# A change to a kernel

A Trainium2 kernel in Tile. Each change is traced through the code before it is run; then its result is given, and at the end why.

## The inputs

From the reference program:

~~~python
D_MODEL = 2048
BATCH = 1
SEQ = 256
DEPTH = 2
N_A_LAYERS = DEPTH // 2
N_B_LAYERS = DEPTH - N_A_LAYERS
MEM_LEN = 256
MEM_HEADS = 4
MEM_HEAD_DIM = 128
MEM_WIDTH = MEM_HEADS * MEM_HEAD_DIM
MIX_WIDTH = D_MODEL
POOL_WIDTH = MIX_WIDTH - MEM_WIDTH
POOL_WINDOWS = (2, 4, 8, 16)
N_POOL_GROUPS = len(POOL_WINDOWS)
POOL_GROUP = POOL_WIDTH // N_POOL_GROUPS
DIFF_HEAD_DIM = 64
DIFF_V_DIM = 2 * DIFF_HEAD_DIM
DIFF_HEADS = POOL_WIDTH // DIFF_V_DIM
DIFF_QK_WIDTH = DIFF_HEADS * DIFF_HEAD_DIM
DIFF_V_WIDTH = DIFF_HEADS * DIFF_V_DIM
KV_WIDTH = 2 * DIFF_QK_WIDTH + DIFF_V_WIDTH
ROPE_THETA = 500000.0
ROPE_DIM = DIFF_HEAD_DIM // 4
D_FF = 4 * D_MODEL
Q_BLOCK = 128
EPS = 1e-6
NEG_INF = -1e30
kernel_name = 'yoco_pool_diffattn_memory_hybrid'
_drawn_inputs = setup_inputs
def setup_inputs(seed: int = 0) -> dict:
    key = jax.random.key(seed)
    ks = jax.random.split(key, 20)
    f32 = jnp.float32
    def nrm(k, shape, scale):
        return jax.random.normal(k, shape, f32) * scale
    def gain(k, shape, noise=0.02):
        return 1.0 + noise * jax.random.normal(k, shape, f32)
    return {
        'x': nrm(ks[0], (BATCH, SEQ, D_MODEL), 1.0),
        'mem': nrm(ks[1], (BATCH, MEM_LEN, D_MODEL), 1.0),
        'mix_norm': gain(ks[2], (DEPTH, D_MODEL)),
        'w_in': nrm(ks[3], (DEPTH, D_MODEL, MIX_WIDTH), D_MODEL ** -0.5),
        'w_out': nrm(ks[4], (DEPTH, MIX_WIDTH, D_MODEL), 0.5 * MIX_WIDTH ** -0.5),
        'mem_norm': gain(ks[5], (DEPTH, D_MODEL)),
        'w_mem_kv': nrm(ks[6], (DEPTH, D_MODEL, 2 * MEM_WIDTH), D_MODEL ** -0.5),
        'mem_q_norm': gain(ks[7], (DEPTH, MEM_HEAD_DIM)),
        'mem_k_norm': gain(ks[8], (DEPTH, MEM_HEAD_DIM)),
        'ffn_norm': gain(ks[9], (DEPTH, D_MODEL)),
        'w_ff1': nrm(ks[10], (DEPTH, D_MODEL, D_FF), D_MODEL ** -0.5),
        'w_ff2': nrm(ks[11], (DEPTH, D_FF, D_MODEL), 0.5 * D_FF ** -0.5),
        'pool_w': nrm(ks[12], (N_A_LAYERS, N_POOL_GROUPS, POOL_GROUP, POOL_GROUP), POOL_GROUP ** -0.5),
        'pool_scale': gain(ks[13], (N_A_LAYERS, POOL_WIDTH), 0.1),
        'kv_norm': gain(ks[14], (D_MODEL,)),
        'w_kv': nrm(ks[15], (D_MODEL, KV_WIDTH), D_MODEL ** -0.5),
        'k_norm': gain(ks[16], (DIFF_HEAD_DIM,)),
        'q_norm': gain(ks[17], (N_B_LAYERS, DIFF_HEAD_DIM)),
        'diff_lambda': nrm(ks[18], (N_B_LAYERS, 4, DIFF_HEAD_DIM), 0.1),
        'subln_norm': gain(ks[19], (N_B_LAYERS, DIFF_V_DIM)),
    }
def setup_inputs(seed=0):
    import zlib
    import numpy as np
    out = dict(_drawn_inputs(seed))
    spreads = {}
    factors = {'mix_norm': 6.318,
     'mem_norm': 8.0,
     'mem_q_norm': 8.0,
     'mem_k_norm': 8.0,
     'ffn_norm': 3.539,
     'kv_norm': 8.0,
     'k_norm': 8.0,
     'q_norm': 8.0,
     'subln_norm': 8.0}
    for name, (base, spread) in spreads.items():
        noise = np.random.default_rng([zlib.crc32(name.encode()), seed]).standard_normal(out[name].shape)
        drawn = base * np.exp(spread * noise) if base else spread * noise
        out[name] = __import__('jax').numpy.asarray(drawn.astype(out[name].dtype))
    for name, factor in factors.items():
        out[name] = (out[name] * factor).astype(out[name].dtype)
    return out
~~~

## The kernel

This version passes the check below. Parts that the changes do not touch are left out, as marked.

~~~python
import math
from contextlib import ExitStack
import numpy as np
import concourse.bass as bass
import concourse.tile as tile
from concourse import mybir
from concourse._compat import with_exitstack
F32 = mybir.dt.float32
F32R = mybir.dt.float32r
BF16 = mybir.dt.bfloat16
AF = mybir.ActivationFunctionType
ALU = mybir.AluOpType
AX = mybir.AxisListType
PSUM = bass.MemoryType.PSUM
P = 128
T = 256
NK = 16
HEADS = 12
EPS = 1e-6
LAM_INIT = 0.8 - 0.6 * math.exp(-0.3)
NH = 725
NBLK = 5800
SLOTS, AHEAD, LOADS, KOFF, RAWS = 6, 3, 3, 2, 4
LAG = 4
DOWN = 36
CN = 0.5 ** (1.0 / 3.0)
LNC = math.log(CN)
G_MIX, G_MEM, G_FFN, G_KV = 0, 32, 64, 96
G_PS, G_MQ, G_MK, G_QN, G_KN, G_SUB = 112, 124, 126, 128, 129, 130
G_QR, G_KR = 131, 163
NPAR = 195
C_ID, C_MASK, C_COS, C_SIN, C_INV = 0, 128, 256, 288, 320
NCST = 336
NLAM = 256
WIN = (2, 4, 8, 16)
class Nothing:
    def _same(self, *a, **k):
        return self
    __call__ = __getattr__ = __getitem__ = __enter__ = _same
    __add__ = __radd__ = __sub__ = __rsub__ = __mul__ = __rmul__ = __floordiv__ = __neg__ = _same
    def __exit__(self, *a):
        return False
class Plan:
    def __init__(self):
        self.entries = []
        self.npos = 0
        self.jobs = []
        self.slabs = []
        self.whole = set()
    def close(self):
# ... lines 51 to 63 left out
        for p in prep:
# ... lines 65 to 70 left out
            self.need[p] = len(self.loads) - 1
        rows = sorted(self.loads, key=lambda r: r[0] == "N" and 8 * r[1] + 8 > self.npos)
        self.row = {r: h for h, r in enumerate(rows)}
        of = {}
# ... lines 75 to 79 left out
        for r in rows:
            self.order += of[r[1]] if r[0] == "N" else self.slabs[r[1]][r[2]]
class Feed:
    def __init__(self, tc, wst, wpool, rows, plan, dry):
        self.tc, self.nc, self.wst, self.wpool, self.rows = tc, tc.nc, wst, wpool, rows
# ... lines 85 to 88 left out
        self.raw = {}
        self.split = {}
        self.rows_whole = False
        self.extra = None
        if not dry:
            self.hi = wpool.tile([P, SLOTS * 512], F32R, name="hi_ring")
            self.lo = wpool.tile([P, SLOTS * 512], F32R, name="lo_ring")
            self.busy = [False] * (SLOTS + 2)
            self.at = 0
    def load(self, upto):
        while self.lp < min(upto, len(self.plan.loads)):
# ... lines 100 to 102 left out
            if r[0] == "N":
                n = min(1024, (self.plan.npos - 8 * r[1]) * P)
                t = self.wpool.tile([P, 1024], F32, tag="raw", bufs=RAWS, name=f"raw{h}")
            else:
                t = self.rows.tile([P, 1024], F32, tag="rows", bufs=3, name=f"slab{h}")
            step = 512 if self.lp == 0 else 1024
            for c in range(0, n, step):
                m = min(step, n - c)
# ... lines 111 to 113 left out
    def _slots(self, n):
        total = SLOTS + 2 if self.extra else SLOTS
        a = self.at
        if a < SLOTS < a + n:
# ... lines 118 to 120 left out
        if any(self.busy[a : a + n]):
            return None
        for i in range(a, a + n):
            self.busy[i] = True
        self.at = a + n
        return a
    def _split(self, job, src, n):
        a = self._slots(n)
        if a is None:
            return False
        if a < SLOTS:
            hi, lo = self.hi[:, a * 512 : (a + n) * 512], self.lo[:, a * 512 : (a + n) * 512]
        else:
            c = (a - SLOTS) * 512
            hi, lo = (self.extra[:, b + c : b + c + n * 512] for b in (0, 1024))
        cast = self.nc.scalar.copy(hi, src)
        if self.pp < 2:
            self.tc.keep_in_program_order(cast)
# ... lines 139 to 172 left out
    def fill(self, job):
        i = self.plan.where[job]
        while self.pp < min(i + 1 + AHEAD, len(self.plan.prep)):
            if not self._prepare(self.plan.prep[self.pp]):
                assert self.pp > i
                break
            self.pp += 1
    def free(self, job):
        for i in self.split.pop(job)[2]:
            self.busy[i] = False
    def skip(self, what):
        if self.dry:
            self.plan.entries.append(what)
        self.pos += what[4]
# ... lines 187 to 204 left out
    def block(self, what):
        hi, lo = self.quad(what)
        s = slice(self.pos % 4 * P, self.pos % 4 * P + P)
        return hi[:, s], lo[:, s]
    def used(self, n=1):
        self.pos += n
        if self.dry:
            self.plan.npos = self.pos
        elif (self.pos - 1) // 8 in self.plan.whole:
            if self.pos % 8 == 0:
                self.free(("R", self.pos // 8 - 1))
        elif self.pos % 4 == 0:
            self.free(("N", self.pos // 4 - 1))
    def slab(self, rows):
        if self.dry:
            self.plan.slabs.append(rows)
        self.slab_no += 1
        return self.slab_no - 1
    def job(self, n, j):
        job = ("S", n, j)
        if self.dry:
            self.plan.jobs.append(job)
            return Nothing(), Nothing()
        self.fill(job)
        return self.split[job][:2]
    def job_used(self, n, j):
        if not self.dry:
            self.free(("S", n, j))
# ... lines 233 to 252 left out
def trunk(ctx: ExitStack, tc: tile.TileContext, *args):
    plan = Plan()
    none = Nothing()
    program(none, none, plan, True, *[none] * len(args))
    plan.close()
    program(ctx, tc, plan, False, *args)
    return plan.order
def program(ctx, tc, plan, dry, xT, memT, par, lam, cst, wst, yT):
    nc = tc.nc
    cp = ctx.enter_context(tc.tile_pool(name="cp", bufs=1))
    sp = ctx.enter_context(tc.tile_pool(name="sp", bufs=1))
    wp = ctx.enter_context(tc.tile_pool(name="wp", bufs=1))
    tp = ctx.enter_context(tc.tile_pool(name="tp", bufs=1))
    vp = ctx.enter_context(tc.tile_pool(name="vp", bufs=1))
    pp = ctx.enter_context(tc.tile_pool(name="pp", bufs=1, space=PSUM))
# ... lines 268 to 272 left out
    def at(d, fn, rank=0):
        pend.setdefault(now[0] + d, []).append((rank, fn))
    def tick():
        now[0] += 1
        for _, fn in sorted(pend.pop(now[0], []), key=lambda r: r[0]):
            fn()
    def flush():
        while pend:
            tick()
    def vt(name):
        return vp.tile([P, T], F32, tag="v", bufs=6, name=name)
    def bk(tag, name, shape=(P, 512)):
        return pp.tile(list(shape), F32, tag=tag, bufs=1, name=name)
    turnm = [0]
    def mmt(name):
        turnm[0] += 1
        return bk(f"m{(turnm[0] - 1) % 3}", name)
    def stt(out, a, s, b, op0, op1, **kw):
        nc.vector.scalar_tensor_tensor(out=out, in0=a, scalar=s, in1=b, op0=op0, op1=op1, **kw)
    param = cp.tile([P, NPAR], F32, name="param")
    const = cp.tile([P, NCST - P], F32, name="const")
    memraw = sp.tile([P, NK, T], F32, tag="S1", name="memraw")
    resid = sp.tile([P, NK, T], F32, name="resid")
    gmem = cp.tile([P, NK], F32, name="gmem")
    nc.scalar.dma_start(gmem, par[:, G_MEM : G_MEM + NK])
    def load_mem(k, n):
        nc.sync.dma_start(memraw[:, k : k + n, :], memT[:, k : k + n, :])
    def load_x(k, n):
        nc.sync.dma_start(resid[:, k : k + n, :], xT[:, k : k + n, :])
# ... lines 302 to 314 left out
    load_mem(5, 2)
    ident = const[:, C_ID : C_ID + P]
    ones_d = cp.tile([P, P], F32, name="ones_d")
    ones_h = cp.tile([P, 2], F32, name="ones_h")
    eps = cp.tile([P, 1], F32, name="eps")
    lnc = cp.tile([P, 1], F32, name="lnc")
    nc.vector.memset(ones_d, 1.0 / 2048)
    ones_r = cp.tile([P, P], F32R, name="ones_r")
# ... lines 323 to 326 left out
    warm = pp.tile([P, P], F32, tag="st", bufs=1, name="warm")
    for _ in range(9):
        nc.tensor.matmul(warm, ones_d, ones_d, start=True, stop=True)
    def gcol(c):
        return param[:, c : c + 1]
    def rsqrt(out, mean):
        l = vt("rs_l")
        nc.scalar.activation(l, mean, AF.Ln, bias=eps)
        h = vt("rs_h")
        nc.scalar.activation(h, l, AF.Exp, bias=lnc, scale=-0.5)
        t = vt("rs_t")
        nc.scalar.activation(t, h, AF.Square)
        t2 = vt("rs_t2")
        stt(t2, mean, EPS, t, ALU.add, ALU.mult)
        stt(out, t2, 3.0 * CN * CN, h, ALU.subtract, ALU.mult, reverse0=True)
    def rough(lns, n):
        w = [cp.tile([P, 16], F32, tag="w8", bufs=8, name="rc")[:, :n] for _ in range(2)]
        for c, v, kw in lns:
            nc.scalar.activation(w[0][:, c], v, AF.Ln, **kw)
        nc.scalar.activation(w[1], w[0], AF.Exp, bias=lnc, scale=-0.5)
        return w[1]
    def rsqrt_cols(out, v, h=None):
        n = v.shape[-1]
        if h is None:
            h = rough([(slice(0, n), v, {})], n)
        w = [cp.tile([P, 16], F32, tag="w8", bufs=8, name="rc")[:, :n] for _ in range(2)]
        nc.vector.tensor_mul(w[0], h, h)
        nc.vector.tensor_mul(w[1], w[0], v)
        stt(out, w[1], 3.0 * CN * CN, h, ALU.subtract, ALU.mult, reverse0=True)
    def stat(name):
        return pp.tile([P, T], F32, tag="st", bufs=1, name=name)
    def split_gain(dst, src, g):
        nc.scalar.activation(dst[:, 0:T], src, AF.Copy, scale=g)
        stt(dst[:, T : 2 * T], src, g, dst[:, 0:T].bitcast(F32), ALU.mult, ALU.subtract)
    def split_plain(dst, src):
        nc.scalar.copy(dst[:, 0:T], src)
        nc.vector.tensor_sub(dst[:, T : 2 * T], src, dst[:, 0:T].bitcast(F32))
    def a_part(ps, w, l, n, ks, xs, first=True, last=True):
        ks = list(ks)
        i = 0
        while i < len(ks):
            two = []
            for k in ks[i : i + (1 if feed.pos % 2 else 2)]:
                two.append((i, k, *feed.block((w, l, k, n, 1))))
                feed.used()
# ... lines 372 to 381 left out
    def c_tile(ps, w, l, n, ks, xs):
        for i, k in enumerate(ks):
            hi, lo = feed.block((w, l, k, n, 1))
            nc.tensor.matmul(ps[:, 0:T], hi, xs[:, k, 0:T], start=i == 0, stop=False)
            nc.tensor.matmul(ps[:, 0:T], hi, xs[:, k, T : 2 * T], start=False, stop=False)
            nc.tensor.matmul(ps[:, 0:T], lo, xs[:, k, 0:T], start=False, stop=i == len(ks) - 1)
            feed.used()
            if feed.pos % 4 == 0:
                tick()
    def wide_step(ps, what, xs, k, i=None, w_first=False):
        i = k if i is None else i
        hi, lo = feed.quad(what)
        xh, xl = ([xs[:, k, o + t * P : o + t * P + P] for t in range(2)] for o in (0, T))
        steps = [(t, j) for t in range(2) for j in range(3)]
        if w_first:
            steps.sort(key=lambda s: s[1] == 2)
        for t, j in steps:
            a, b = ((xh[t], hi), (xl[t], hi), (xh[t], lo))[j]
# ... lines 400 to 404 left out
    def b_tile(ps, w, l, c, xs, ks=range(NK)):
        for i, k in enumerate(ks):
            wide_step(ps, (w, l, k, c, 4), xs, k, i)
    def rstd_from(name):
        st = stat("st_" + name)
        parts = tp.tile([P, 2, T], F32R, tag="rowsq", bufs=1, name="parts")
        split_plain(parts.rearrange("p a t -> p (a t)"), acc[name])
        for i in range(2):
            nc.tensor.matmul(st, ones_r, parts[:, i, :], start=i == 0, stop=i == 1)
        r = vp.tile([P, T], F32, tag="r_" + name, name="r_" + name)
        rsqrt(r, st)
        return r
    def columns(name):
        st = stat("tc_" + name)
        for i in range(2):
            nc.tensor.matmul(
                st[:, 2 * i : 2 * i + 2], acc[name][:, i * P : i * P + P], ones_d[:, 0:2],
                start=True, stop=True,
            )
        v = cp.tile([P, 2], F32, tag="m2", bufs=12, name="cv")
        nc.vector.tensor_scalar_add(v, st[:, 0:4].rearrange("p (a b) -> p a b", b=2)[:, :, 0], EPS)
        col = cp.tile([P, 2], F32, tag="c_" + name, name="c_" + name)
        rsqrt_cols(col, v)
        col2 = cp.tile([P, 2], F32, tag="d_" + name, name="d_" + name)
        nc.vector.tensor_mul(col2, col, col)
        return col, col2
    def key_rows(ps, cols, d):
        n = 512 // d
        raw = tp.tile([P, 2, 512], F32, tag="rows", bufs=3, name="krow")
        v = vp.tile([P, 2, n], F32, tag="w16", bufs=6, name="kv")
        for t in range(2):
            nc.scalar.activation(raw[:, t, :], ps[t], AF.Copy, scale=cols[0][:, t : t + 1])
            sq = tp.tile([P, 512], F32, tag="rowsq", bufs=1, name="ksq")
# ... lines 438 to 443 left out
        y = vp.tile([P, 2 * n], F32, tag="w16", bufs=6, name="ky")
# ... lines 445 to 448 left out
            nc.vector.tensor_mul(rows, rows, yb)
        return raw
    def query_rows(ps, cols, d):
        raw = tp.tile([P, 2, 512], F32, tag="rows", bufs=3, name="qrow")
        n = 512 // d
        v = vp.tile([P, 2 * n], F32, tag="w16", bufs=6, name="qv")
        for t in range(2):
            nc.scalar.copy(raw[:, t, :], ps[t])
            sq = tp.tile([P, 512], F32, tag="rowsq", bufs=1, name="qsq")
            nc.scalar.activation(sq, raw[:, t, :], AF.Square, scale=d ** -0.5)
            nc.vector.tensor_reduce(
                out=v[:, n * t : n * t + n], in_=sq.rearrange("p (h d) -> p h d", d=d),
                axis=AX.X, op=ALU.add,
            )
            nc.vector.tensor_scalar(
                out=v[:, n * t : n * t + n], in0=v[:, n * t : n * t + n],
                scalar1=cols[1][:, t : t + 1], scalar2=EPS, op0=ALU.mult, op1=ALU.add,
            )
        return raw, v
    def query_scale(v, cols):
        n = v.shape[-1] // 2
        y = vp.tile([P, 2 * n], F32, tag="y16", bufs=3, name="qy")
        rsqrt_cols(y, v)
        for t in range(2):
            nc.vector.tensor_scalar_mul(
                y[:, n * t : n * t + n], y[:, n * t : n * t + n], cols[0][:, t : t + 1]
            )
        return y
    def rope(raw, tabs):
        rows = raw.rearrange("p t (h d) -> p t h d", d=64)
        c, s = (x.rearrange("p (t d) -> p t d", t=2).unsqueeze(2) for x in tabs)
        a = cp.tile([P, 2, 8, 16], F32, tag="rope_a", bufs=1, name="ra")
        b = vp.tile([P, 2, 8, 16], F32, tag="rope_b", bufs=1, name="rb")
        nc.vector.tensor_mul(a, rows[:, :, :, 0:16], c.to_broadcast([P, 2, 8, 16]))
        nc.vector.tensor_mul(
            b[:, :, :, 0:8], rows[:, :, :, 8:16], s[:, :, :, 0:8].to_broadcast([P, 2, 8, 8])
        )
        nc.vector.tensor_mul(
            b[:, :, :, 8:16], rows[:, :, :, 0:8], s[:, :, :, 8:16].to_broadcast([P, 2, 8, 8])
        )
        nc.vector.tensor_add(rows[:, :, :, 0:16], a, b)
    def rope_tables(g, name):
        tabs = []
        for i, c in enumerate((C_COS, C_SIN)):
            t = cp.tile([P, 32], F32, name=f"{name}{i}")
            gb = param[:, g + 16 * i : g + 16 * i + 16].unsqueeze(1).to_broadcast([P, 2, 16])
            nc.vector.tensor_mul(
                t.rearrange("p (a b) -> p a b", a=2),
                const[:, c - P : c - P + 32].rearrange("p (a b) -> p a b", a=2), gb,
            )
            tabs.append(t)
        return tabs
    def turned(raw, i, tag):
        t4 = bk(tag, "tr", (P, 2, T))
        for c in range(2):
            for t in range(2):
                nc.tensor.transpose(
                    t4[:, c, t * P : t * P + P], raw[:, t, (i + c) * P : (i + c) * P + P], ident
                )
        return t4
    def turn_rows(raw, i, dst, g, tag=None):
        nc.scalar.activation(dst, turned(raw, i, tag or ("o" if i else "t")), AF.Copy, scale=g)
    held = {}
    def mem_query(src, gq, cols):
        q = vt("mq")
        sq = vt("mq_sq")
        nc.scalar.activation(sq, src, AF.Square)
        nc.scalar.activation(q, src, AF.Copy, scale=gq)
        y = cp.tile([P, 2], F32, tag="m2", bufs=12, name="mq_y")
        def stats():
            st = held["t"][:, 384:388]
            for t in range(2):
                nc.tensor.matmul(
                    st[:, 2 * t : 2 * t + 2], sq[:, t * P : t * P + P], ones_h,
                    start=True, stop=True,
                )
            v2 = cp.tile([P, 2], F32, tag="m2", bufs=12, name="mq_v")
            nc.vector.tensor_mul(v2, st.rearrange("p (a b) -> p a b", b=2)[:, :, 0], cols[1])
            nc.vector.tensor_scalar_add(v2, v2, EPS)
            def scale():
                rsqrt_cols(y, v2)
                nc.vector.tensor_mul(y, y, cols[0])
            at(1, scale)
        at(2, stats, 2)
        return q, y
    def mem_head(q, y, k, v, e, pT, out, lag, tag):
        def scores():
            s = bk(tag, "ms", (P, 2, T))
            for t in range(2):
                nc.tensor.matmul(s[:, t, :], q[:, t * P : t * P + P], k, start=True, stop=True)
            m = cp.tile([P, 2], F32, tag="m2", bufs=12, name="mm_max")
            nc.vector.tensor_reduce(out=m, in_=s, axis=AX.X, op=ALU.max, negate=True)
            nc.vector.tensor_mul(m, m, y)
            z = cp.tile([P, 2], F32, tag="m2", bufs=12, name="mm_sum")
            for t in range(2):
                nc.scalar.activation(
                    e[:, t, :], s[:, t, :], AF.Exp, bias=m[:, t : t + 1], scale=y[:, t : t + 1],
                    accum_out=z[:, t : t + 1],
                )
            def norm():
                zr = cp.tile([P, 2], F32, tag="m2", bufs=12, name="mm_rec")
                nc.vector.reciprocal(zr, z)
                for t in range(2):
                    nc.vector.tensor_scalar_mul(e[:, t, :], e[:, t, :], zr[:, t : t + 1])
            at(2, norm)
        def turn():
            t4 = bk("t", "mt", (P, 2, T))
            for mb in range(2):
                for t in range(2):
                    nc.tensor.transpose(
                        t4[:, mb, t * P : t * P + P], e[:, t, mb * P : mb * P + P], ident
                    )
            nc.scalar.copy(pT, t4)
        def pv():
            o = bk("o", "mo", (P, T))
            for mb in range(2):
                nc.tensor.matmul(o, v(mb), pT[:, mb, :], start=mb == 0, stop=mb == 1)
            nc.scalar.copy(out[:, 0:T], o)
            nc.vector.tensor_sub(out[:, T : 2 * T], o, out[:, 0:T].bitcast(F32))
        at(lag, scores, 3)
        at(lag + 4, turn, 2)
        at(lag + 8, pv, 1)
    def mem_gain(l):
        g = cp.tile([P, 1], F32, tag=f"mqg{l}", name=f"mqg{l}")
        nc.vector.tensor_scalar_mul(g, gcol(G_MQ + l), 128.0 ** -0.5)
        return g
    def add_square(key, src, first, act=False):
        if first:
            acc[key] = vp.tile([P, T], F32, tag="acc", bufs=1, name="acc")
            nc.gpsimd.tensor_mul(acc[key], src, src)
            return
        sq = vt("psq")
        if act:
            nc.scalar.activation(sq, src, AF.Square)
        else:
            nc.gpsimd.tensor_mul(sq, src, src)
        nc.gpsimd.tensor_add(acc[key], acc[key], sq)
    def later_square(n):
        if n == 0:
            acc["x"] = vp.tile([P, T], F32, tag="acc", bufs=1, name="acc")
            nc.scalar.activation(acc["x"], resid[:, 0, :], AF.Square)
            return
        sq = vt("later")
        nc.scalar.activation(sq, resid[:, n, :], AF.Square)
        nc.vector.tensor_add(acc["x"], acc["x"], sq)
    def resid_add(ps, n):
        nc.vector.tensor_add(resid[:, n, :], resid[:, n, :], ps[:, 0:T])
        nc.vector.tensor_add(resid[:, n, :], resid[:, n, :], ps[:, T : 2 * T])
    def resid_done(n, splits, square=True):
        for dst, g in splits:
            split_gain(dst[:, n, :], resid[:, n, :], gcol(g + n))
        if square:
            add_square("x", resid[:, n, :], n == 0)
    def ffn(l, xs, tags, done):
        ZS, SS = 22, 5
        za = sp.tile([P, NK, 512], F32R, tag=tags[0], name=f"za{l}")
        zb = sp.tile([P, NK, 512], F32R, tag=tags[1], name=f"zb{l}")
        room = sp.tile([P, 4096], F32, tag="big", name=f"room{l}")
        feed.extra = None if dry else sp.tile([P, 2048], F32R, tag="half", name=f"slot{l}")
# ... lines 608 to 616 left out
        def zs(j, n=1):
            s = j % ZS
            t, s = (za, s) if s < NK else (zb, s - NK)
            return t[:, s : s + n, :]
        def z(j):
            return zs(j)[:, 0, :]
        def sit(i):
            s = ZS - NK + 2 * (i % SS)
            return zb[:, s : s + 2, :].rearrange("p a c -> p (a c)")
        def both(i):
            return pairs[i % 3].rearrange("p (a c) -> p a c", a=2)
        def convert(i, late):
# ... lines 629 to 631 left out
            a11, a21, s3, s4, a12, a22, _, s2 = (part[:, c, :] for c in range(8))
            sums = pairs[i % 3].rearrange("p (a c) -> p a c", a=2)[:, :, T : 2 * T]
            def add():
                nc.vector.tensor_add(u, u, v)
            def relu():
                stt(u, u, 0.0, r[0].unsqueeze(1).to_broadcast([P, 2, T]), ALU.max, ALU.mult)
            def square():
                nc.scalar.activation(u, u, AF.Square)
            def high():
                assert dry or (2 * i < ZS or downs[0] >= 8 * ((2 * i + 1 - ZS) // NK + 1)), i
                nc.scalar.copy(zs(2 * i, 2)[:, :, 0:T], u)
            def low():
                whole[0] = 2 * i + 2
                zz = zs(2 * i, 2)
                nc.vector.tensor_sub(zz[:, :, T : 2 * T], u, zz[:, :, 0:T].bitcast(F32))
            def combine():
                nc.vector.tensor_sub(s3, a21, a11)
                nc.vector.tensor_add(
                    part[:, 6:8, :], a22.unsqueeze(1).to_broadcast([P, 2, P]), part[:, 1:3, :]
                )
                nc.vector.tensor_sub(s4, a12, s2)
            def sums_high():
                assert dry or ran[0] > i - SS, i
                nc.scalar.copy(sit(i)[:, 0:512].rearrange("p (a c) -> p a c", a=2), sums)
            def sums_low():
                h, l = (sit(i)[:, c : c + 512].rearrange("p (a c) -> p a c", a=2) for c in (0, 512))
                nc.vector.tensor_sub(l, sums, h.bitcast(F32))
                made[0] = i
            steps = (add, relu, square, high, low, combine, sums_high, sums_low)
# ... lines 661 to 677 left out
        def up_tile(j, ps):
            narrow(ps, "w_ff1", j, list(range(NK)), lambda k: xs[:, k, :])
            if not r:
                r.append(rstd_from("x"))
            nc.scalar.copy(pairs[j // 2 % 3][:, 512 * (j % 2) : 512 * (j % 2) + 512], ps)
            if j % 2:
                convert(j // 2, (1, 1, 2, 2, 3, 4, 5, 6) if j == 63 else (1, 2, 3, 4, 6, 7, 8, 10))
        def down_tile(q, n, ps):
            ks = list(range(q * NK, q * NK + NK))
# ... lines 687 to 701 left out
            downs[0] += 1
            nc.scalar.copy(dout, ps)
            def add():
                nc.vector.tensor_add(resid[:, n, :], resid[:, n, :], dout[:, 0:T])
                nc.vector.tensor_add(resid[:, n, :], resid[:, n, :], dout[:, T : 2 * T])
                if q == 3:
                    done(n)
            at(1, add)
        def bank():
            return pp.tile([P, 512], F32, tag="st", bufs=1, name="x_bank")
        def slab_jobs(i):
# ... lines 713 to 715 left out
            def plain(c, t):
                zk = z(2 * i + c)
                return zk[:, t * P : t * P + P], zk[:, T + t * P : T + t * P + P]
            def summed(c):
                return sit(i)[:, c * P : c * P + P], sit(i)[:, 512 + c * P : 512 + c * P + P]
            sides = (
                ((0, lambda: plain(0, 0)), (1, lambda: plain(1, 0))),
                ((2, lambda: summed(2)),),
                ((3, lambda: summed(3)), (4, lambda: summed(1))),
                ((5, lambda: summed(0)), (6, lambda: plain(1, 1))),
            )
            def run(j):
                assert dry or made[0] >= i, i
                hi, lo = feed.job(n, j)
                for c, (p, a) in enumerate(sides[j]):
                    s = slice(512 * c, 512 * c + 512)
                    (ah, al), ps = a(), banks[p]
                    nc.tensor.matmul(ps, al, hi[:, s], start=i == 0, stop=False)
                    nc.tensor.matmul(ps, ah, hi[:, s], start=False, stop=False)
                    nc.tensor.matmul(ps, ah, lo[:, s], start=False, stop=i == 31)
                feed.job_used(n, j)
                if j == 3:
                    ran[0] = i + 1
            return run
        def open_banks():
            ms = [f"m{(turnm[0] + i) % 3}" for i in range(3)]
            for p, tag in enumerate((*ms, "n0", "n1", "o", "t")):
                banks.append(bk(tag, f"p{p}"))
        def finish_banks():
            p1, p2, p5, p6, p3, p7, p4 = banks
            low = tp.tile([P, 2, 512], F32, tag="rows", bufs=3, name="c_a")
            upp = tp.tile([P, 2, 512], F32, tag="rows", bufs=3, name="c_b")
            c11, c12 = upp[:, 0, :], upp[:, 1, :]
            u, v = low[:, 0, :], low[:, 1, :]
            add, sub = nc.vector.tensor_add, nc.vector.tensor_sub
            nc.scalar.copy(u, p1)
            nc.scalar.copy(v, p5)
            add(c11, u, p2)
            add(u, u, p6)
# ... lines 755 to 759 left out
            def turn(h):
                c = 8 + 2 * h
                t4 = pp.tile([P, 2, T], F32, tag="t", bufs=1, name="ct")
                for e in range(2):
                    n = (2 * h + e) // 4
                    w = (2 * h + e) % 4 * P
                    for t, side in enumerate((upp, low)):
                        nc.tensor.transpose(t4[:, e, t * P : t * P + P], side[:, n, w : w + P], ident)
                nc.vector.tensor_add(resid[:, c : c + 2, :], resid[:, c : c + 2, :], t4)
                done(c)
                done(c + 1)
            for h in range(4):
                at(8 + h, lambda h=h: turn(h))
        tiles = [("f", j) for j in range(NK)]
        for q in range(3):
            n = 0
            for j in range(NK):
                tiles.append(("f", NK * q + NK + j))
                for _ in range((0, 2, 2, 1, 1, 1, 1)[j] if j < 7 else 0):
                    tiles.append(("d", q, n))
                    n += 1
# ... lines 781 to 784 left out
        def go(part):
            for t in part:
                for i, j in gaps.get(t, ()):
# ... lines 788 to 794 left out
                    if (i, j) == (31, 3):
                        finish_banks()
                        banks.append(None)
                if t >= len(tiles) - 3:
                    feed.extra = None
                ps = mmt("ff") if len(banks) != 7 else bank()
                if tiles[t][0] == "f":
                    up_tile(tiles[t][1], ps)
                else:
                    down_tile(*tiles[t][1:], ps)
        go(range(ups))
        def last():
            go(range(ups, len(tiles)))
            feed.rows_whole = False
        return last
    big = sp.tile([P, 4096], F32, tag="big", name="big0")
    half = sp.tile([P, 2048], F32, tag="half", name="half0")
# ... lines 812 to 823 left out
    mems = sp.tile([P, NK, 512], F32R, tag="S0", name="mems0")
    xs = sp.tile([P, NK, 512], F32R, tag="S2", name="xs0")
    def mem_chunk(k):
        split_gain(mems[:, k, :], memraw[:, k, :], gmem[:, k : k + 1])
    def x_chunk(k):
        split_gain(xs[:, k, :], resid[:, k, :], gcol(G_MIX + k))
    def two_squares(key, src, k):
        two = src[:, k : k + 2, :].rearrange("p a t -> p (a t)")
        if k == 0:
            acc[key] = tp.tile([P, 2 * T], F32, tag="acc2", bufs=1, name="acc2")
            nc.scalar.activation(acc[key], two, AF.Square)
            return
        sq = tp.tile([P, 512], F32, tag="rowsq", bufs=1, name="sq2")
        nc.scalar.activation(sq, two, AF.Square)
        nc.vector.tensor_add(acc[key], acc[key], sq)
        if k == NK - 2:
            both, acc[key] = acc[key], vp.tile([P, T], F32, tag="acc", bufs=1, name="acc")
            nc.vector.tensor_add(acc[key], both[:, 0:T], both[:, T : 2 * T])
    mem_chunk(0)
    kps = [mmt("mk0") for _ in range(2)]
    vps = [bk(f"n{i}", "mv0") for i in range(2)]
    mem_c = []
    for k in range(NK):
# ... lines 847 to 866 left out
    for i in range(2):
        at(8, lambda i=i: turn_rows(mrow, 2 * i, mk[:, 2 * i : 2 * i + 2, :], gcol(G_MK)))
    mv = tp.tile([P, 2, 512], F32, tag="rows", bufs=3, name="mv0")
    for t in range(2):
        nc.scalar.activation(mv[:, t, :], vps[t], AF.Copy, scale=mem_c[0][:, t : t + 1])
    cat = sp.tile([P, NK, 512], F32R, tag="S0", name="cat0")
# ... lines 873 to 875 left out
    ld = cp.tile([P, 2], F32, tag="m2", bufs=12, name="ld")
# ... lines 877 to 880 left out
    le = cp.tile([P, 2], F32, tag="m2", bufs=12, name="le")
    nc.scalar.activation(le, ld, AF.Exp)
    nlam = cp.tile([P, 1], F32, name="nlam")
# ... lines 884 to 886 left out
    x_r, x_c = [], []
    ps = [mmt("mq0"), bk("o", "mq0")]
    for k in range(NK):
        if 1 <= k < 7:
# ... lines 891 to 899 left out
    mq0 = tp.tile([P, 4, T], F32, tag="rows", bufs=3, name="mq0")
    for i in range(2):
        at(4, lambda i=i: turn_rows(rows0, 2 * i, mq0[:, 2 * i : 2 * i + 2, :], mqg0))
    for h in range(4):
        mem_head(
            mq0[:, h, :], y0.rearrange("p (t h) -> p t h", t=2)[:, :, h], mk[:, h, :],
            lambda mb, h=h: mv[:, mb, h * P : h * P + P], ebuf[h % 2], pTb, cat[:, 12 + h, :],
            6 + 4 * h, f"n{h % 2}",
        )
    pooled = sp.tile([P, 12, 512], F32R, tag="S1", name="pooled")
    def group_u(g):
        up = ups[g % 2]
        for c in range(3):
            ps = mmt("u")
            a_part(ps, "w_in", 0, 3 * g + c, range(NK), xs)
            low = vt("u_c")
            nc.scalar.copy(low, ps[:, T : 2 * T])
            nc.vector.tensor_add(low, ps[:, 0:T], low)
            nc.vector.tensor_mul(up[:, c, 16:], low, x_r[0])
# ... lines 919 to 927 left out
        for i, (o, a, b) in enumerate(steps):
            at(i + 1, lambda o=o, a=a, b=b: nc.vector.tensor_add(o, a, b))
        res = sbs[(g + 1) % 2][:, :, 16:]
        def mean():
            stt(res, cur[:, :, 16:], 1.0 / w, up[:, :, 16:], ALU.mult, ALU.subtract)
            inv = const[:, C_INV - P : C_INV - P + w].unsqueeze(1).to_broadcast([P, 3, w])
            nc.vector.tensor_mul(res[:, :, 0:w], cur[:, :, 16 : 16 + w], inv)
            nc.vector.tensor_sub(res[:, :, 0:w], res[:, :, 0:w], up[:, :, 16 : 16 + w])
        at(g + 2, mean)
        for c in range(3):
            at(g + 3 + c, lambda c=c: split_plain(pooled[:, 3 * g + c, :], res[:, c, :]))
    def group_w(g):
        for n in range(3):
            ps = bk(("n0", "n1", "o")[n], "pw")
            for i in range(3):
                hi, lo = feed.block(("pool_w", g, i, n, 1))
# ... lines 944 to 951 left out
    def out_tiles(l, cat, lead, ks, fx, between):
# ... lines 953 to 957 left out
        for n in range(NK):
            if n < 3:
                ps = first[n]
                a_part(ps, "w_out", l, n, ks, cat, first=False)
            else:
                ps = mmt("wo")
                a_part(ps, "w_out", l, n, sum(lead, []) + ks, cat)
# ... lines 965 to 973 left out
    def last_group():
        group_w(0)
        flush()
    fx = sp.tile([P, NK, 512], F32R, tag="S2", name="fx0")
    lead0 = [9, 10, 11, 6, 7, 8, 3, 4, 5, 12, 13, 14, 15]
    out_tiles(0, cat, [lead0], [0, 1, 2], fx, last_group)
    feed.skip(("w_ff1", 0, 0, 0, 4))
    down = ffn(0, fx, ("S1", "S0"), lambda n: None)
    mraw = {}
    def mem_again(p):
        mraw[p] = wp.tile([P, 4, T], F32, tag="raw", bufs=RAWS, name="memraw1")
        nc.sync.dma_start(mraw[p], memT[:, 4 * p : 4 * p + 4, :])
    def mem_ring(k):
        if k == 0:
            mraw["ring"] = sp.tile([P, 4, 512], F32R, tag="half", name="mring")
        split_gain(mraw["ring"][:, k % 4, :], mraw[k // 4][:, k % 4, :], gcol(G_MEM + 16 + k))
    at(DOWN - 14, lambda: mem_again(0))
    for k in range(3):
        at(DOWN - 3 + k, lambda k=k: mem_ring(k))
    at(DOWN - 2, lambda: mem_again(1))
    down()
    x_kv = sp.tile([P, NK, 512], F32R, tag="S2", name="x_kv")
    for n in range(NK):
        at(2 + n, lambda n=n: resid_done(n, [(x_kv, G_KV)], False))
        at(18 + n // 2, lambda n=n: later_square(n))
    x_mx = sp.tile([P, NK, 512], F32R, tag="S0", name="x_mx")
    for n in range(NK):
        at(30 + 2 * n, lambda n=n: split_gain(x_mx[:, n, :], resid[:, n, :], gcol(G_MIX + 16 + n)))
    c1 = []
    at(28, lambda: c1.extend(columns("x")))
    kv = sp.tile([P, 4096], F32, tag="big", name="big1")
    vv = kv[:, 0:3072].rearrange("p (a d) -> p a d", a=2)
    mk1 = kv[:, 3072:4096].rearrange("p (h t) -> p h t", h=4)
    mqg1 = mem_gain(1)
    kps = [mmt("mk1") for _ in range(2)]
    vps = [bk(f"n{i}", "mv1") for i in range(2)]
    for k in range(NK):
        if k + 3 < NK:
# ... lines 1012 to 1017 left out
    for i in range(2):
        at(
            8 + 2 * i,
            lambda i=i: turn_rows(mrow1, 2 * i, mk1[:, 2 * i : 2 * i + 2, :], gcol(G_MK + 1), "t"),
        )
    mv1 = tp.tile([P, 2, 512], F32, tag="rows", bufs=3, name="mv1")
    for t in range(2):
        nc.scalar.activation(mv1[:, t, :], vps[t], AF.Copy, scale=mem_c[0][:, t : t + 1])
    cat1 = sp.tile([P, NK, 512], F32R, tag="S1", name="cat1")
    halves = (slice(0, 64), slice(64, 128))
    def turn_keys(rows, i, chunk):
        t4 = turned(rows, i, "o" if i else "t")
        m, h = chunk // 6, 2 * (chunk % 6)
        for g, r in enumerate(halves):
            high, low = (
                cat1[x, h + g : h + g + 3 : 2, m * T : m * T + T] for x in (r, halves[1 - g])
            )
            nc.scalar.activation(high, t4[r], AF.Copy, scale=gcol(G_KN)[r])
            stt(low, t4[r], gcol(G_KN)[r], high.bitcast(F32), ALU.mult, ALU.subtract)
    ktab = rope_tables(G_KR, "krope")
    qtab = rope_tables(G_QR, "qrope")
    qcol = cp.tile([P, 1], F32, name="qcol")
    nc.vector.tensor_scalar_mul(qcol, gcol(G_QN), 0.125)
    def pair_of_banks(c, name):
        if c % 2:
            return [bk(f"n{i}", name) for i in range(2)]
        return [mmt(name) for _ in range(2)]
    for c in range(3):
        ps = pair_of_banks(c, "k1") if c else [mmt("k1"), bk("o", "k1")]
        b_tile(ps, "w_kv", 0, c, x_kv)
        rows = key_rows(ps, c1, 64)
        rope(rows, ktab)
        for i in range(2):
            at(
                10,
                lambda i=i, c=c, rows=rows: turn_keys(rows, 2 * i, 4 * c + 2 * i),
            )
    for c in range(3):
# ... lines 1056 to 1061 left out
    att = sp.tile([P, 8192], F32, tag="S2", name="att")
    off = [0]
    def carve(n):
        off[0] += n
        return att[:, off[0] - n : off[0]]
# ... lines 1067 to 1072 left out
    qodd = sp.tile([P, 4, 512], F32R, tag="half", name="qodd")
# ... lines 1074 to 1081 left out
    def turn_queries(rows, i, block, spot):
        t4 = bk(spot, "tq", (P, 2, T))
        for c in range(2):
            for t in range(2):
                nc.tensor.transpose(
                    t4[:, c, t * P : t * P + P], rows[:, t, (i + c) * P : (i + c) * P + P], ident
                )
        t4 = t4.rearrange("p m t -> p (m t)")
        if i == 0:
            for g, r in enumerate(halves):
                high, low, other = block[r, g, :], block[r, 2 + g, :], block[halves[1 - g], g, :]
                nc.scalar.activation(high, t4[r], AF.Copy, scale=qcol[r])
                stt(low, t4[r], qcol[r], high.bitcast(F32), ALU.mult, ALU.subtract)
                if g:
                    nc.sync.dma_start(other.bitcast(F32), high.bitcast(F32))
                else:
                    nc.scalar.activation(other, t4[r], AF.Copy, scale=qcol[r])
            return
        both = wp.tile([P, 2, 512], F32R, tag="raw", bufs=RAWS, name="both")
        nc.scalar.activation(both[:, 0, :], t4, AF.Copy, scale=qcol)
        stt(both[:, 1, :], t4, qcol, both[:, 0, :].bitcast(F32), ALU.mult, ALU.subtract)
        for g, r in enumerate(halves):
            nc.sync.dma_start(block[r, g : g + 3 : 2, :].bitcast(F32), both[r].bitcast(F32))
            nc.sync.dma_start(
                block[halves[1 - g], g, :].bitcast(F32), both[r, 0, :].bitcast(F32)
            )
    gsub = cp.tile([P, 1], F32, name="gsub")
    nc.vector.tensor_scalar_mul(gsub, gcol(G_SUB), 1.0 - LAM_INIT)
    idb = cp.tile([P, P], BF16, name="idb")
    nc.vector.tensor_copy(idb, ident)
    mkb = cp.tile([P, P], BF16, name="mkb")
    mask = vt("mask")[:, 0:P]
    nc.sync.dma_start(mask, cst[:, C_MASK : C_MASK + P])
    nc.vector.tensor_copy(mkb, mask)
    def diff_head(h, q, y, lag):
        j = h // 2
        e1, e0, a, aT = e1b[h % 2], e0b[h % 2], ab[h % 2], aTb[h % 2]
        yh = y.rearrange("p (t j m h) -> p t j m h", t=2, j=2, m=2)[:, :, j % 2, :, h % 2]
        ez = vp.tile([P, 2], F32, tag="m4", bufs=6, name="ez")
        def scores():
            s1 = bk("n0", "s1", (P, 2, T))
            s0 = bk("n1", "s0", (P, 2, P))
            for s, n in ((s1, T), (s0, P)):
                for m in range(2):
                    for i in range(2):
                        nc.tensor.matmul(
                            s[:, m, :], q[i][:, m, n - P : n], cat1[:, h, m * T : m * T + n],
                            start=i == 0, stop=False,
                        )
                    nc.tensor.matmul(s[:, m, n - P : n], idb, mkb, start=False, stop=True)
            mx = vp.tile([P, 4], F32, tag="m4", bufs=6, name="mx")
            z = vp.tile([P, 4], F32, tag="m4", bufs=6, name="z")
            for t, s in ((1, s1), (0, s0)):
                mi = mx[:, 2 * t : 2 * t + 2]
                nc.vector.tensor_reduce(out=mi, in_=s, axis=AX.X, op=ALU.max, negate=True)
                nc.vector.tensor_mul(mi, mi, yh[:, t, :])
            for t, s, e in ((1, s1, e1), (0, s0, e0)):
                for m in range(2):
                    c = 2 * t + m
                    nc.scalar.activation(
                        e[:, m, :], s[:, m, :], AF.Exp, bias=mx[:, c : c + 1],
                        scale=yh[:, t, m : m + 1], accum_out=z[:, c : c + 1],
                    )
            def norm():
                z0, z1 = (z.rearrange("p (t m) -> p t m", m=2)[:, :, m] for m in range(2))
                zr = cp.tile([P, 2], F32, tag="m2", bufs=12, name="zr")
                nc.vector.reciprocal(zr, z1)
                zl = cp.tile([P, 2], F32, tag="m2", bufs=12, name="zl")
                stt(zl, z0, nlam, zr, ALU.mult, ALU.mult)
                for t, e, dst in ((1, e1, a[:, P : P + T]), (0, e0, a[:, 0:P])):
                    stt(dst, e[:, 1, :], zl[:, t : t + 1], e[:, 0, :], ALU.mult, ALU.add)
                stt(ez, z0, EPS, z0, ALU.mult, ALU.mult)
            at(2, norm)
        def turn():
            held["t"] = bk("t", "dt")
            t3 = held["t"][:, 0:384]
            for i in range(3):
                nc.tensor.transpose(t3[:, i * P : i * P + P], a[:, i * P : i * P + P], ident)
            nc.scalar.copy(aT, t3)
        osb = []
        def pv():
            o = bk("o", "do", (P, 2, P))
            hs = slice(h * P, h * P + P)
            nc.tensor.matmul(o[:, 0, :], aT[:, 0:P], vv[:, 0, hs], start=True, stop=True)
            nc.tensor.matmul(o[:, 1, :], aT[:, P:T], vv[:, 0, hs], start=True, stop=False)
            nc.tensor.matmul(o[:, 1, :], aT[:, T : T + P], vv[:, 1, hs], start=False, stop=True)
            ss = cp.tile([P, 2], F32, tag="m2", bufs=12, name="o_ss")
            junk = vt("o_sq")
            for t in range(2):
                nc.scalar.activation(
                    junk[:, t * P : t * P + P], o[:, t, :], AF.Square, accum_out=ss[:, t : t + 1]
                )
            h2 = rough(
                [(slice(t, t + 1), ss[:, t : t + 1], dict(scale=1.0 / P, bias=ez[:, t : t + 1])) for t in range(2)],
                2,
            )
            def norm():
                v = cp.tile([P, 2], F32, tag="m2", bufs=12, name="o_v")
                stt(v, ss, 1.0 / P, ez, ALU.mult, ALU.add)
                yo = cp.tile([P, 2], F32, tag="m2", bufs=12, name="o_y")
                rsqrt_cols(yo, v, h2)
                x = vt("osb").rearrange("p (a b) -> p a b", a=2)
                for t in range(2):
                    nc.vector.tensor_scalar_mul(x[:, t, :], o[:, t, :], yo[:, t : t + 1])
                osb.append(x)
            at(3, norm)
        def back():
            f = bk("st", "o_t", (P, T))
            for t in range(2):
                nc.tensor.transpose(f[:, t * P : t * P + P], osb[0][:, t, :], ident)
            split_gain(cat1[:, h, :], f, gsub)
        at(lag, scores, 0)
        at(lag + 4, turn, 1)
        at(lag + 8, pv, 3)
        at(lag + (13 if h < 11 else 12), back, 4)
    for c in range(3):
        ps = pair_of_banks(0, "q1")
        b_tile(ps, "w_in_q", 1, c, x_mx)
        rows, v = query_rows(ps, c1, 64)
        rope(rows, qtab)
        y = query_scale(v, c1)
        for i in range(2):
            j = 2 * c + i
            q = qb[j % 2]
            spot = "st" if i else f"m{(turnm[0] + 2) % 3}"
            at(
                4,
                lambda i=i, j=j, rows=rows, spot=spot: turn_queries(rows, 2 * i, qblocks[j % 2], spot),
                i,
            )
            for g in range(2):
                diff_head(2 * j + g, q[g], y, 6 + 4 * (2 * i + g))
    ma, mb, mc = (f"m{(turnm[0] + i) % 3}" for i in range(3))
    for h in range(4):
        ps = bk((ma, mb, mc, mb)[h], "mq1")
        c_tile(ps, "w_in", 1, 12 + h, range(NK), x_mx)
        q, y = mem_query(ps[:, 0:T], mqg1, c1)
        mem_head(
            q, y, mk1[:, h, :], lambda c, h=h: mv1[:, c, h * P : h * P + P],
            em1, pT1, cat1[:, 12 + h, :], 4, ma,
        )
    fx1 = sp.tile([P, NK, 512], F32R, tag="S0", name="fx1")
    spots = (mc, mb, "n0", "n1", ma)
    low = list(range(8))
    parts = [(0, low), (1, low), (0, [12, 8]), (1, [12, 8]), (2, low + [12, 8]), (3, low + [12, 8])]
    parts += [(n, [13, 9, 14]) for n in range(4)] + [(4, low + [12, 8, 13, 9, 14])]
    parts += [(n, [10, 15, 11]) for n in range(5)]
    opened = {}
    left = {n: NK for n in range(5)}
    for n, part in parts + [(n, range(NK)) for n in range(5, NK)]:
        first = n not in opened
        if first:
            opened[n] = bk(spots[n % 5], "wo")
        left[n] = left.get(n, NK) - len(part)
        a_part(opened[n], "w_out", 1, n, part, cat1, first=first, last=left[n] == 0)
        if left[n] == 0:
            resid_add(opened[n], n)
            if n < 5:
                at(2 + n, lambda n=n: resid_done(n, [(fx1, G_FFN + 16)]))
            else:
                resid_done(n, [(fx1, G_FFN + 16)])
    flush()
    down = ffn(1, fx1, ("S2", "S1"), lambda n: nc.sync.dma_start(yT[:, n, :], resid[:, n, :]))
    down()
    flush()
    assert feed.pos + 16 * feed.slab_no == NBLK, feed.pos
def _constants():
    c = np.zeros((P, NCST), np.float32)
    c[:, C_ID : C_ID + P] = np.eye(P)
    c[:, C_MASK : C_MASK + P] = np.where(np.arange(P)[None, :] > np.arange(P)[:, None], -1e30, 0.0)
    pos = np.arange(T, dtype=np.float32)
    inv = np.float32(500000.0) ** (-(np.arange(8, dtype=np.float32) * np.float32(2.0)) / np.float32(16.0))
    ang = (pos[:, None] * inv[None, :].astype(np.float32)).astype(np.float32)
    cos, sin = np.cos(ang), np.sin(ang)
    for t in range(2):
        r = slice(t * P, t * P + P)
        c[:, C_COS + 16 * t : C_COS + 16 * t + 16] = np.concatenate([cos[r], cos[r]], 1)
        c[:, C_SIN + 16 * t : C_SIN + 16 * t + 16] = np.concatenate([-sin[r], sin[r]], 1)
    c[:, C_INV : C_INV + 16] = (1.0 / np.arange(1, 17)).astype(np.float32)
    return c
def _params(a):
    p = np.zeros((P, NPAR), np.float32)
    for l in range(2):
        p[:, G_MIX + 16 * l : G_MIX + 16 * l + 16] = a["mix_norm"][l].reshape(16, P).T
        p[:, G_MEM + 16 * l : G_MEM + 16 * l + 16] = a["mem_norm"][l].reshape(16, P).T
# ... lines 1267 to 1271 left out
    for c, rows, g in ((G_QN, G_QR, a["q_norm"][0]), (G_KN, G_KR, a["k_norm"])):
        for b in (0, 64):
            p[b : b + 16, c] = 1.0
            p[b + 16 : b + 64, c] = g[16:]
        p[:, rows : rows + 32] = np.concatenate([g[0:16], g[8:16], g[0:8]])[None]
    p[:, G_SUB] = a["subln_norm"][0]
    return p
def kernel(**inputs):
# ... lines 1280 to 1282 left out
    def chunks(v):
        return np.ascontiguousarray(v.reshape(T, NK, P).transpose(2, 1, 0))
# ... lines 1285 to 1292 left out
    args = [
        nc.dram_tensor(n, v.shape, mybir.dt.from_np(v.dtype), kind="ExternalInput").ap()
        for n, v in arrays.items()
    ]
    args.append(nc.dram_tensor("in_w", (NH, P, 1024), F32, kind="ExternalInput").ap())
    args.append(nc.dram_tensor("out_y", (P, NK, T), F32, kind="ExternalOutput").ap())
# ... lines 1299 to 1302 left out
    mats["pool_w"] = a["pool_w"][0]
    mats["w_kv"] = a["w_kv"][None]
    q = a["w_in"][:, :, :1536].reshape(2, 2048, 2, 3, 2, P)
    mats["w_in_q"] = q.transpose(0, 1, 3, 4, 2, 5).reshape(2, 2048, 1536)
# ... lines 1307 to 1318 left out
~~~

## The check

Each version is built for the chip and then run in the instruction-level simulator with its race detector on. The run must end, and the outputs must be finite and agree with the reference within bounds. A version can fail by a data race, a semaphore race, a deadlock, NaN or inf, wrong values, a read of memory that it has not written, or a refusal by the build. The simulator fills memory that was never written with NaN and refuses most reads of bytes that still belong to an earlier tile. Tile gives a tile its slot at its first write; tiles of one tag take their slots in the order in which the code first writes them, while other ready work may be reordered; a deadlock over slots is found when the kernel is built.

## Change 1, to the kernel above

~~~diff
--- before.py
+++ after.py
@@ -529,7 +529,7 @@
                 rsqrt_cols(y, v2)
                 nc.vector.tensor_mul(y, y, cols[0])
             at(1, scale)
-        at(2, stats, 2)
+        at(2, stats, -1)
         return q, y
     def mem_head(q, y, k, v, e, pT, out, lag, tag):
         def scores():
@@ -1184,7 +1184,7 @@
                 for t in range(2):
                     nc.vector.tensor_scalar_mul(x[:, t, :], o[:, t, :], yo[:, t : t + 1])
                 osb.append(x)
-            at(3, norm)
+            at(2, norm)
         def back():
             f = bk("st", "o_t", (P, T))
             for t in range(2):
@@ -1192,8 +1192,8 @@
             split_gain(cat1[:, h, :], f, gsub)
         at(lag, scores, 0)
         at(lag + 4, turn, 1)
-        at(lag + 8, pv, 3)
-        at(lag + (13 if h < 11 else 12), back, 4)
+        at(lag + 8, pv, -2)
+        at(lag + 12, back, -1)
     for c in range(3):
         ps = pair_of_banks(0, "q1")
         b_tile(ps, "w_in_q", 1, c, x_mx)
~~~

### Trace

1. The hunks.
 - `mem_query`: `stats` keeps delay 2, but its rank goes from 2 to -1. It writes `held["t"][:, 384:388]` (PSUM tag "t", one buffer) and first-writes `v2` (tag "m2", 12 buffers).
 - `diff_head.pv`: `norm` moves from 3 to 2 ticks after `pv`. It reads `o` (tag "o"), `ez` ("m4") and `ss`, and writes `osb` ("v").
 - `diff_head` schedule: `pv` rank 3 to -2; `back` from lag+13 (12 for head 11) to lag+12, rank 4 to -1.

2. `pv` and its `norm`. With scores at tick s: turn is s+4, pv s+8, norm now s+10, back s+12. The next head's `pv` takes "o" at s+12, after norm's last read of `o` at s+10. `aTb[h % 2]` is written at s+4, read at s+8, and rewritten by head h+2 at s+12. `osb[0]` exists from s+10, two ticks before `back`. All in order.

3. `ez` and tag "m4". Does a new tile displace `ez(h)` too early? `ez(h+2)` is first written at s+10 by scores' norm, rank 0. `pv` now runs before `scores` at tick s+8, so its norm is inserted first, and the stable sort emits the read of `ez(h)` first. That is earlier than before.

4. `back` at s+12 follows `pv(h+1)` and precedes `scores(h+3)`. It takes a fresh "st" tile, as `bk("st", "o_t", (P, T))` shows, transposes into it and splits it at once. `turn_queries` also uses "st" for one short emission. Closed.

5. `stats` depends on which tile `held["t"]` names when it runs. Let N be the tick after the last `b_tile(ps, "w_in_q", 1, c, x_mx)`. Ticks inside `wide_step` are not printed, but everything below counts from N. Heads 8..11 have lags 6, 10, 14, 18, so turn(8) is N+10, turn(9) N+14, turn(10) N+18. `c_tile` consumes 16 blocks and ticks when `feed.pos % 4 == 0`: four ticks. So `mem_query` 0..3 run at N+4, N+8, N+12, N+16, and stats at N+6, N+10, N+14, N+18.

6. `mem_head` has lag 4: scores at N+8, N+12, ...; its `turn` at N+12, N+16, .... That turn does `t4 = bk("t", "mt", (P, 2, T))`, a new tile of tag "t", without touching `held`.

7. First trips. stats(1) at N+10 now precedes turn(8) and uses dt(7), written at N+6; no other "t" tile has been written in between, as the first `mt` is at N+12. Harmless. stats(0) is similar, one head earlier.

8. stats(2) at N+14. Under rank 2 it followed turn(9), rank 1, which had just set `held["t"] = bk("t", "dt")`. Under rank -1 it precedes turn(9), so it names dt(8) from N+10. But mt(0) was first written at N+12 in the one "t" slot. So the slot of mt(0) requires the release of dt(8), and that release waits on every accessor, including the later stats(2) matmuls and `nc.vector.tensor_mul(v2, st...)`.

9. Can the scheduler simply lift stats(2) above mt(0)? Other ready work may be reordered, so a cycle has to be shown. At N+12 mem `scores(1)` (rank 3) follows mem `turn(0)` (rank 2). It first-writes `z` of tag "m2" through `nc.scalar.activation(e[:, t, :], ..., accum_out=z...)`. For layer 1 `e` is `em1` for all four heads, so that write must wait until the mt(0) transposes have read `em1`. stats(2) then first-writes `v2`, also tag "m2", later in code. Tiles of one tag are first written in code order, so v2(2) follows z(1).

10. The cycle: mt(0) waits for dt(8)'s release; that needs the `tensor_mul` into v2(2); v2(2) comes after z(1); z(1) waits for mt(0)'s transposes of `em1`. No order satisfies it. The allocation of `em1` is in lines left out, but its passing unchanged to each `mem_head` is printed.

11. stats(3) at N+18 repeats it: it names dt(9) from N+14 after mt(1) took "t" at N+16. The PSUM columns and operands of stats are unchanged and legal.

12. Weighing: the pv, norm and back moves hold. The stats rank is the fault: a retired tile of a single-buffer tag is used after its successor. Memory never gets read wrongly, because the release waits for all accessors. The forecast is a slot deadlock, expected at build, before any value could be compared.

Verdict before the run: it deadlocks (chance of passing: 6 in 100).

### Result

The version deadlocked.

~~~text
DeadlockException: Deadlock detected!
Tile slab485_12624 (needed by I-12625, InstDMACopy from kernel.py::111) is waiting for a slot of tag 'rows' of pool 'tp' (bufs=3); all of that tag's slots are held by mv1_8666, slab477_12463, slab478_12483.
Tile mt_11184 (needed by I-11185, InstMatmult from kernel.py::558) is waiting for a slot of tag 't' of pool 'pp' (bufs=1); all of that tag's slots are held by dt_11121.
Tile ms_11360 (needed by I-11361, InstMatmult from kernel.py::538) is waiting for a slot of tag 'm2' of pool 'pp' (bufs=1); all of that tag's slots are held by ms_11190.
Tile wo_11454 (needed by I-11457, InstMatmult from kernel.py::374) is waiting for a slot of tag 'm0' of pool 'pp' (bufs=1); all of that tag's slots are held by mq1_11204.
Tile raw445_11585 (needed by I-11586, InstDMACopy from kernel.py::111) is waiting for a slot of tag 'raw' of pool 'wp' (bufs=4); all of that tag's slots are held by raw441_11315, raw442_11386, raw443_11475, raw444_11536.
If the tiles on a line above must be live at the same time, raise bufs= for their tag or give some of them another tag.
  line 1299, in kernel: with tile.TileContext(nc) as tc:
~~~

## Trying a fix

Steps 8 to 10 found it: `mt_11184` waits for the one slot of "t" in `pp`, held by `dt_11121`, the tile `stats(2)` names at rank -1. The other lines are waits that likely follow. Restoring rank 2 puts `turn(9)` first, so `held["t"]` is current.

~~~diff
--- before.py
+++ after.py
@@ -530,5 +530,5 @@
                 nc.vector.tensor_mul(y, y, cols[0])
             at(1, scale)
-        at(2, stats, -1)
+        at(2, stats, 2)
         return q, y
     def mem_head(q, y, k, v, e, pT, out, lag, tag):
~~~

At N+6, N+10, N+14 and N+18, rank 1 `turn` now precedes rank 2 `stats`, so `stats` uses a dt tile written in the same tick and no mt tile lies between. The moved `pv`, `norm` and `back` stay. With norm at s+10, its reads of `o` and `ez` precede their successors in code, and `osb` is written before `back` at s+12. The left-out allocations and tick positions leave a small risk of a second slot cycle. Chance of passing: 93 in 100.

The patched version passed the check.

The run confirms that rank 2 removes the deadlock and that the moved `pv`, `norm` and `back` pass beside it; it was not run on a chip. It does not separate those moves or print the closing edge. The patch cures the fault, giving up only the earlier place of `stats` in its tick. Delay 3 at rank -1 would also follow `turn`, untested. The forecast's N+6 for `turn(7)` rests on left-out ticks in `wide_step`.

## Why change 1 failed

Tile releases a tile only after all of its accessors, and, as stated with the check, first-writes tiles of one tag in code order. An accessor emitted after the successor's first write is safe only if it can move ahead of it; the order of the "m2" tiles in SBUF (not the PSUM tag "m2" of pool `pp` that the message names), likely with the shared `em1`, forbids that here. Before the change, rank 2 put `stats` after `turn`, rank 1, in the same tick.

On a chip. The build stops while the instructions are being ordered, so no program exists and nothing reaches a chip.

The trace in hindsight. The forecast was right. Step 8 decided it, and the recount of its ticks agrees: memory queries at N+4, N+8, N+12, N+16; turns of heads 8 to 10 at N+10, N+14, N+18; first `mt` at N+12. The result settles the wait on "t" and its holder.

Step 10's link through `v2`, `z` and `em1` fits the message, which does not print it. It rests on the left-out allocation of `em1`. Step 5 avoids the unprinted ticks of `wide_step` by counting from N, but step 7 places dt(7) at N+6, which needs 16 ticks in the last `b_tile`. The repeat in step 11 was not reached separately. Steps 2 to 4 found no fault, and the patched version keeps those moves and passes. Step 2 names only the next head's `pv` as the taker of "o". For heads 8 to 11 the memory `pv` takes it in the very tick of `norm`, N+16 for head 8, where rank 0 puts `norm` ahead of rank 1.

To carry over. When a change reorders a callback that reads a tile through a shared name such as `held["t"]`, work out tick by tick which tile the name holds, and whether a later tile that needs its slot is first written before that use. If one is, work out whether the use can still move ahead of that write.
